# A change to a kernel

A Trainium2 kernel in raw Bass. Each change is traced through the code before it is run; then its result is given, and at the end why.

## The inputs

From the reference program:

~~~python
D_MODEL = 2048
BATCH = 1
SEQ = 256
DEPTH = 2
CHUNK = 64
N_A_LAYERS = DEPTH // 2
N_B_LAYERS = DEPTH - N_A_LAYERS
MEM_LEN = 256
MEM_HEADS = 4
MEM_WIDTH = D_MODEL // 4
MEM_HEAD_DIM = MEM_WIDTH // MEM_HEADS
MAIN_WIDTH = D_MODEL - MEM_WIDTH
SSM_HEAD_DIM = 64
SSM_HEADS = MAIN_WIDTH // SSM_HEAD_DIM
SSM_GROUPS = 4
SSM_STATE = 128
CONV_WIDTH = 4
SSM_CONV_DIM = MAIN_WIDTH + 2 * SSM_GROUPS * SSM_STATE
IN_A_WIDTH = MAIN_WIDTH + SSM_CONV_DIM + SSM_HEADS + MEM_WIDTH
DT_MIN = 1e-3
DT_MAX = 1e-1
ATTN_HEAD_DIM = 64
ATTN_HEADS = MAIN_WIDTH // ATTN_HEAD_DIM
KV_HEADS = 4
WINDOW = 128
WINDOW_CHUNKS = WINDOW // CHUNK
ROPE_THETA = 10000.0
IN_B_WIDTH = MAIN_WIDTH + MEM_WIDTH
KV_WIDTH = 2 * KV_HEADS * ATTN_HEAD_DIM
PEER_HEADS = 8
PEER_KEYS = 128
PEER_EXPERTS = PEER_KEYS * PEER_KEYS
PEER_QUERY_DIM = 128
PEER_TOPK = 16
PEER_BLOCK = 128
DEEPNORM_ALPHA = (2.0 * DEPTH) ** 0.25
DEEPNORM_BETA = (8.0 * DEPTH) ** -0.25
LN_EPS = 1e-5
RMS_EPS = 1e-5
~~~

The reference program's inputs, by name, type and shape:

~~~text
x: float32 [1, 256, 2048]
mem: float32 [1, 256, 2048]
positions: int32 [1, 256]
w_in_a: float32 [1, 2048, 4632]
conv_w: float32 [1, 4, 2560]
conv_b: float32 [1, 2560]
dt_bias: float32 [1, 24]
a_log: float32 [1, 24]
d_skip: float32 [1, 24]
ssm_norm_g: float32 [1, 1536]
w_kv_shared: float32 [2048, 512]
w_in_b: float32 [1, 2048, 2048]
attn_sinks: float32 [1, 24]
w_mem_kv: float32 [2, 2048, 1024]
w_out: float32 [2, 2048, 2048]
ln_g: float32 [2, 2, 2048]
ln_b: float32 [2, 2, 2048]
peer_wq: float32 [2, 2048, 1024]
peer_subkeys: float32 [2, 8, 2, 128, 64]
peer_u: float32 [2, 16384, 2048]
peer_v: float32 [2, 16384, 2048]
~~~

## The kernel

This version passes the check below. Parts that the changes do not touch are left out, as marked.

~~~python
import itertools
import concourse.bass as bass
from concourse import mybir
F32 = mybir.dt.float32
F32R = mybir.dt.float32r
U32 = mybir.dt.uint32
I32 = mybir.dt.int32
BF16 = mybir.dt.bfloat16
ALU = mybir.AluOpType
ACT = mybir.ActivationFunctionType
AX = mybir.AxisListType
P = 128
TOK = 256
NT = TOK // P
D = 2048
KC = D // P
PC = D // 2
RING = 4
QX = 4
CQ = KC // QX
AHEAD = 3
# ... lines 22 to 31 left out
PEER_H = 8
KEYS = 128
TOPK = 16
UNITS = NT * PEER_H
PITCH = TOK + 4
LPAD = CONV_W - 1
ALPHA = 4.0 ** 0.25
EPS = 1e-5
NEG = -3.0e38
MASKED = -1.0e30
S_MEM, S_INA, S_OUT, S_WQ, S_EXP, S_INB = 16, 36, KC, PEER_H, KEYS, 20
# ... lines 43 to 47 left out
P_V0 = P_U0 + 2 * S_EXP
P_INB = P_V0 + 2 * S_EXP
# ... lines 50 to 52 left out
P_V1 = P_U1 + 2 * S_EXP
P_END = P_V1 + 2 * S_EXP
T_MEM = 0
T_INA = T_MEM + S_MEM
T_WQ0 = T_INA + S_INA
T_U0 = T_WQ0 + S_WQ
T_INB = T_U0 + S_EXP
T_WQ1 = T_INB + S_INB
T_U1 = T_WQ1 + S_WQ
R_SINK, R_DTB, R_ALOG, R_END = 0, 24, 48, 72
C_CONVW = R_END
C_CONVB = C_CONVW + XBC_C * CONV_W
C_DSKIP = C_CONVB + XBC_C
C_NORMG = C_DSKIP + MC
C_LN = C_NORMG + MC
# ... lines 68 to 74 stand in the diff
NS = 64
ND = TOK - NS
PAIRS = PEER_H * TOPK // 2
SLOTS = 3
BODY = 4
TRIPS_E = S_EXP // BODY
HEAD_TRIPS = 16
REP_TRIP = 7
WIDE = 8
SPREAD0, SPREAD_END = HEAD_TRIPS * BODY // WIDE, S_EXP // WIDE
QUADS = ND // 4
Q_TRIP = QUADS // (SPREAD_END - SPREAD0)
Q_PIECE = (2, 4, 7, 10, 12, 15)
DOT_PIECE = (2, 5, 8, 10, 13, 15)
GATE_SLAB = tuple((p + 1) // 2 - 1 for p in Q_PIECE)
# ... lines 90 to 100 stand in the diff
SLAB_TRIG, SLAB_VTR, SLAB_SIN, SLAB_ROPE, SLAB_KDUP = 2, 4, 4, 5, 8
ROPES = 2 + MC
def rope_chunk(n):
    return n if n < 2 else n + 2
def ropes_at(k):
    return (0, 1) if k == SLAB_ROPE else (k - SLAB_ROPE + 1,) if SLAB_ROPE < k < SLAB_ROPE + ROPES - 1 else ()
class Chain:
    def __init__(self, eng, sem, settled=None):
        self.settled = settled
        self.eng, self.sem, self.n, self.loop = eng, sem, 0, None
    def value(self):
        if self.loop is None:
            return self.n
        i, start, per, base = self.loop
        return (i - start) * per + (base + self.n)
    def mark(self, ins):
        ins.then_inc(self.sem, 1)
        self.n += 1
# ... lines 119 to 126 left out
    def link(self, ins):
        self.mark(ins)
        self.sync()
# ... lines 130 to 132 left out
    def leave(self, trips):
        _, _, per, base = self.loop
        assert self.n == per, self.n
        self.loop, self.n = None, base + per * trips
def build(nc, dram):
# ... lines 138 to 152 left out
    arena = sb("arena", [P, S_EXP * TOK], F32)
# ... lines 154 to 158 left out
    hring = sb("hring", [P, BODY, ND], F32)
    act_at = at[0]
    act_t = sb("act_t", [P, 2, ND], F32)
    act = sb("act", [P, 2, 2 * TOK], F32R)
    act_l, act_h = act[:, :, 0:TOK], act[:, :, TOK:2 * TOK]
    ffn_dup, ffn_l, ffn_h = act[:, :, 0:NS], act[:, :, NS:NS + ND], act[:, :, NS + ND:NS + 2 * ND]
    hot_at = act_at - (BODY - HOUT) * ND * 4
    at[0] = max(at[0], hot_at + 2 * 2 * 4 * P * 4)
    hot = sb("hot", [P, 2, 2, 4, P], F32, offset=hot_at)
    sel_t = sb("sel_t", [P, 2, ND], F32)
    cross = sb("cross", [P, TOK], F32R)
    iota = sb("iota", [P, P], F32)[:, :]
    par = sb("par", [P, PAR], F32)
    idx = sb("idx", [P, PAIRS], U32)
    hid = sb("hid", [P, PAIRS], F32)
    ident_r = sb("ident_r", [P, P], F32R)[:, :]
# ... lines 175 to 180 stand in the diff
            n *= k
        assert off + n <= S_EXP * TOK
        v = arena[:, off:off + n]
        if dt is not F32:
            v = v.bitcast(dt)
        names = "abcd"[:len(shape)]
        if len(shape) == 1:
            return v
        return v.rearrange(f"p ({' '.join(names)}) -> p {' '.join(names)}",
                           **{c: k for c, k in zip(names[1:], shape[1:])})
    psc = nc.psum_tensor("ps", [P, 8, 512], F32)
    ctxs.append(psc)
    ps = psc.__enter__()
    proj = A(0, S_INA, PITCH)
# ... lines 195 to 229 left out
    xn = A(0, NT, D)
    xt = A(4096, KC, TOK)
    lnst = A(20200, NT, 4, 6)
    lnmv = A(20300, NT, 8)
    qt = A(8192, PEER_H, TOK)
    subk = A(10240, PEER_H, KEYS)
    sc = A(12288, UNITS, 2, KEYS)
    sw = A(16384, 2, 2, KEYS)
    top_v = A(16896, 2, TOPK)
    top_i = A(16928, 2, TOPK, dt=U32)
    top_f = A(16960, 2, TOPK)
    cand = A(16992, 2, TOPK, TOPK)
    best_v = A(17504, TOPK)
    best_i = A(17520, 3, TOPK, dt=U32)
    best_f = A(17568, 2, TOPK)
# ... lines 245 to 251 stand in the diff
    gate_of = A(KEPT * ND, S_EXP - KEPT, ND)
    gbuf = [A(S_EXP * ND + j * D, D) for j in range(SLOTS)]
    xrep = A(S_EXP * ND + SLOTS * D, D)
    vacc, y_tile, low_t = xrep, xrep, gbuf[0]
    gate_s = sel_t[:, 0, 0:PAIRS]
    gate_t = par[:, R_DTB:R_DTB + ND]
    raw_full = [sem(f"raw_full{j}") for j in range(RING)]
    hi_ready, lo_ready, piece_used = sem("hi_ready"), sem("lo_ready"), sem("piece_used")
    evac_done, cross_out, fold_done = sem("evac_done"), sem("cross_out"), sem("fold_done")
    consts_in, l0_in, subk_in, l1_in = (sem(n) for n in ("consts_in", "l0_in", "subk_in", "l1_in"))
    memx_in = [sem(f"memx_in{q}") for q in range(QX)]
    eps_set, ident_loaded = sem("eps_set"), sem("ident_loaded")
    xh_ready, x_ready = sem("xh_ready"), sem("x_ready")
    vtr_ready, vn_ready, spill_done = sem("vtr_ready"), sem("vn_ready"), sem("spill_done")
# ... lines 266 to 282 left out
    var_ready, std_ready, rstd_ready = sem("var_ready"), sem("std_ready"), sem("rstd_ready")
    xn0_ready, xn1_ready = sem("xn0_ready"), sem("xn1_ready")
# ... lines 285 to 292 left out
    h_loaded = [sem(f"h_loaded{j}") for j in range(BODY)]
# ... lines 294 to 300 left out
    slot_free, vacc_ready = sem("slot_free"), sem("vacc_ready")
    gs_ready, hid_ready, hidg_ready = sem("gs_ready"), sem("hid_ready"), sem("hidg_ready")
    low_moved, up_moved = sem("low_moved"), sem("up_moved")
# ... lines 304 to 312 left out
    def normalised(layer, g):
        return sum(2 if swa else 1 for swa, _ in (ATT[0] + ATT[1])[:ATT0[layer] + g + 1])
# ... lines 315 to 320 left out
    def _(sp):
        def piece(src, row, p, j, first=False):
            if not first:
# ... lines 324 to 333 left out
        piece(w_in, 0, 0, 0, first=True)
# ... lines 335 to 337 left out
        piece(w_in, 1, 1, 1, first=True)
        load_x("memT", 3)
        piece(w_in, 2, 2, 2, first=True)
        piece(w_in, 3, 3, 3, first=True)
        for dst, name in ((iota, "iota"), (par[:, C_CONVW:C_COLS], "cols")):
            sp.dma_start(dst, dram[name]).then_inc(consts_in, 16)
        sp.dma_start(par[:, 0:R_END], dram["rows"].partition_broadcast(P)).then_inc(consts_in, 16)
# ... lines 345 to 354 left out
        def experts(layer, u0, v0):
            row0 = layer * 2 * S_EXP
# ... lines 357 to 359 left out
            def v_piece(k, n, j):
                sp.wait_ge(lo_ready, k * 2 + (v0 + n - (RING - 1)))
                sp.dma_start(raw[:, j, :], v_in[k + (layer * S_EXP + n // 2), :, n % 2, :]).then_inc(raw_full[j], 16)
# ... lines 363 to 365 left out
            def u_trip(i, stored=()):
                for j in range(BODY):
                    for n in (2 * j, 2 * j + 1):
                        piece(u_in, i * (2 * BODY) + (row0 + n), i * (2 * BODY) + (u0 + n), n % RING)
                    if j in stored:
                        store(i * BODY + (j - 3), j + 1)
            with sp.Fori(0, HEAD_TRIPS) as i:
                u_trip(i)
            u_trip(HEAD_TRIPS, stored=(3,))
            with sp.Fori(HEAD_TRIPS + 1, TRIPS_E) as i:
                u_trip(i, stored=range(BODY))
            for n in range(RING):
                v_piece(0, n, n)
            for k in range(S_EXP - 3, S_EXP):
                store(k, k)
            def v_trip(i, loaded=False, begun=0):
                for j in range(begun // 2, BODY):
                    if loaded:
                        sp.wait_ge(act_ready, i * BODY + (layer * (S_EXP - KEPT) - KEPT + j - BODY + 1))
                        sp.dma_start(hring[:, j, :], h_dram[i * BODY + j, :, :]).then_inc(h_loaded[j], 16)
                    for n in (2 * j, 2 * j + 1):
                        v_piece(i * BODY, n, n % RING)
            v_trip(0, begun=RING)
            for j in range(HOUT):
                sp.wait_ge(h_stored[j], 16 * (layer + 1) * ((S_EXP - KEPT) // HOUT))
            for j in range(BODY):
                sp.dma_start(hring[:, j, :], h_dram[KEPT + j, :, :]).then_inc(h_loaded[j], 16)
            with sp.Fori(1, HEAD_TRIPS + 1) as i:
                v_trip(i)
            with sp.Fori(HEAD_TRIPS + 1, TRIPS_E) as i:
                v_trip(i, loaded=True)
        experts(0, P_U0, P_V0)
        for n in range(RING):
            piece(w_in, P_INB - 4 * S_EXP + n, P_INB + n, n)
        stream(w_in, P_INB - 4 * S_EXP + RING, P_INB + RING, RING)
# ... lines 401 to 406 left out
        stream(w_in, P_INB - 4 * S_EXP + 2 * RING, P_INB + 2 * RING, 2 * (S_INB + S_OUT + S_WQ) - 2 * RING)
# ... lines 408 to 414 left out
    def _(act):
        own = Chain(act, act_own)
        def hi(p, j, first=False):
            if first:
                act.wait_ge(raw_full[j], 16)
            else:
                act.wait_ge(piece_used, p - (RING - 1))
                act.wait_ge(raw_full[j], raw_count(p, j))
            nc.scalar.activation(wh[:, j, :], raw[:, j, :], ACT.Copy).then_inc(hi_ready, 1)
        def raw_count(p, j):
            return (p - j) * (16 // RING) + 16
        def ahead(p0):
            for n in range(AHEAD):
                hi(p0 + n, n)
        def t_stage(p0, t0, n, evac, lead_first=False, done=0, beside=None):
            def close(k, bank, *pieces):
                take_side(p0, k, bank)
                for q, j in pieces[:1]:
                    hi(q, j)
                act.wait_ge(fold_done, k + (t0 + 1))
                evac(k, bank)
                for q, j in pieces[1:]:
                    hi(q, j)
            for j in range(done, RING):
                hi(p0 + j, j, first=lead_first)
# ... lines 440 to 450 left out
        def take_side(p0, k, bank, n=TOK):
# ... lines 452 to 457 left out
        def n_stage(p0, n, source):
            with act.Fori(0, n // 2) as i:
                for s in range(2):
                    for e in range(2):
                        hi(i * RING + (p0 + 2 * s + e), 2 * s + e)
# ... lines 463 to 470 left out
        def attention(layer):
            n0 = ATT0[layer]
            def exps(g, swa):
                s = (n0 + g) % 3
                act.wait_ge(negm_ready, n0 + g + 1)
                for u in range(4):
                    keys = with_sink(s, u) if swa else ssb[:, s, u, :]
                    last = nc.scalar.activation(keys, keys, ACT.Exp,
                                                bias=asm[:, s, 1, u:u + 1], accum_out=asm[:, s, 2, u:u + 1])
# ... lines 480 to 484 left out
            for i in range(len(groups) + 3):
# ... lines 486 to 489 left out
                    act.wait_ge(pt_ready, g + 1)
                    if i - 2 >= 2:
                        act.wait_ge(o_ready, g - 1)
                    n = 3 * P if groups[i - 2][0] else 2 * TOK
                    nc.scalar.activation(pt[:, g % 2, :, 0:n], ps[:, 4:6, 0:n], ACT.Copy).then_inc(pt_evac, 1)
                if 0 <= i - 3 < len(groups):
                    g = n0 + i - 3
                    swa, c = groups[i - 3]
                    act.wait_ge(o_ready, g + 1)
                    if swa:
                        nc.scalar.activation(cat[:, c, :], ps[:, 6 + g % 2, 0:TOK], ACT.Copy,
                                             scale=1.0 / ALPHA).then_inc(o_evac, 1)
                    else:
                        nc.scalar.activation(cat[:, MC + 2 * c:MC + 2 * c + 2, :],
# ... lines 504 to 525 stand in the diff
                act.wait_ge(xtr_ready, 8 * n + b + 1)
                for c in (2 * b, 2 * b + 1):
                    gain, shift = C_LN + 2 * n * KC + c, C_LN + (2 * n + 1) * KC + c
                    nc.scalar.activation(xt[:, c, :], ps[:, b, (c % 2) * TOK:(c % 2 + 1) * TOK], ACT.Identity,
                                         bias=par[:, shift:shift + 1], scale=par[:, gain:gain + 1])\
                        .then_inc(xta_ready, 1)
                if n < 3:
                    act.wait_ge(xta_ready, 8 * n + 2 * (q + 1))
                    act.wait_ge(xtd_ready, 8 * n + 2 * (q + 1))
                    nc.scalar.activation(xh[:, q * CQ:(q + 1) * CQ, :], xt[:, q * CQ:(q + 1) * CQ, :],
                                         ACT.Copy).then_inc(xh_ready, 1)
        def experts(layer, u0, v0, t0):
            def gelu(k, j):
                j %= 2
                act.wait_ge(fold_done, k + (t0 + 1))
                kept = not isinstance(k, int) or k < KEPT
                if not kept:
                    stores = layer * ((S_EXP - KEPT) // HOUT) + (k - KEPT) // HOUT
# ... lines 544 to 552 left out
            def gate_rows(q):
                act.wait_ge(onehot_ready, q + (layer * QUADS + 1))
                for t in range(4):
                    row1 = hot[:, q % 2, 0, t, :]
                    nc.scalar.activation(row1, row1, ACT.Copy,
                                         scale=gate_t[:, 4 * q + t:4 * q + t + 1])\
# ... lines 559 to 562 left out
            def trip(i, slabs, first=False, spread=False, spread_first=False, exp_at=None, final=False):
                for s in range(slabs):
                    if s == exp_at:
                        softmax_exp()
                    ahead = [] if final and s == slabs - 1 else [2 * s + 2, 2 * s + 3]
                    if first and s == 0:
                        ahead = [0, 1, 2, 3]
                    else:
                        take_side(u0, i * slabs + (s - 1), (s - 1) % 2, ND)
                    for n in ahead[:-1]:
                        hi(i * (2 * slabs) + (u0 + n), n % RING)
                    if not (first and s == 0):
                        gelu(i * slabs + (s - 1), s - 1)
                    for n in ahead[-1:]:
                        hi(i * (2 * slabs) + (u0 + n), n % RING)
# ... lines 578 to 585 left out
            trip(0, BODY, first=True)
# ... lines 587 to 589 left out
            with act.Fori(1, HEAD_TRIPS - 1) as i:
                trip(i, BODY)
            trip(HEAD_TRIPS - 1, BODY, exp_at=2)
            for w in range(2):
                act.wait_ge(selt_ready, layer * 3 + w + 1)
                nc.scalar.activation(sel_t[:, w, :], ps[:, 2 + w, NS:TOK], ACT.Copy).then_inc(selt_evac, 1)
            act.wait_ge(selt_ready, layer * 3 + 3)
            nc.scalar.activation(gate_t, ps[:, 6, NS:TOK], ACT.Copy).then_inc(selt_evac, 1)
# ... lines 598 to 600 left out
            take_side(u0, S_EXP - 1, 1, ND)
            gelu(S_EXP - 1, S_EXP - 1)
            gates_out(QUADS - 1)
            def v_trip(i, kept):
                for s in range(2):
                    for e in range(2):
                        hi(i * RING + (v0 + 2 * s + e), 2 * s + e)
                    if kept:
                        source = h_kept[:, i * 2 + s, :]
                    else:
                        act.wait_ge(act_ready, i * 2 + (layer * (S_EXP - KEPT) - KEPT + s + 1))
                        source = act_t[:, s, :]
                    nc.scalar.activation(ffn_h[:, s, :], source, ACT.Copy).then_inc(acth_ready, 1)
                    nc.scalar.activation(ffn_dup[:, s, :], source[:, 0:NS], ACT.Copy).then_inc(dup_ready, 1)
# ... lines 615 to 618 left out
            last = S_EXP // 2 - 2
# ... lines 620 to 623 left out
            act.wait_ge(slot_free, 2 * PAIRS * (layer + 1))
            nc.scalar.activation(low_t[0:NS, :], vacc[NS:P, :], ACT.Copy).then_inc(low_moved, 1)
            for i in range(last, S_EXP // 2):
                v_trip(i, False)
        high_quarter(0, 0)
        hi(P_MEM, 0, first=True)
        high_quarter(0, 1)
        high_quarter(0, 2)
        hi(P_MEM + 1, 1, first=True)
        high_quarter(0, 3)
        hi(P_MEM + 2, 2, first=True)
        hi(P_MEM + 3, 3, first=True)
# ... lines 636 to 651 left out
        own.mark(nc.scalar.activation(dts[:, 2, :], dts[:, 1, :], ACT.Exp, scale=-1.0))
        nc.scalar.activation(dts[:, 4, 0:24], par[:, R_ALOG:R_ALOG + 24], ACT.Exp).then_inc(dte_ready, 1)
        own.sync()
        nc.scalar.activation(dts[:, 3, :], dts[:, 2, :], ACT.Ln, bias=1.0).then_inc(dtl_ready, 1)
# ... lines 656 to 667 left out
        for h in range(SSM_HEADS):
            s = h % 2
            act.wait_ge(row_ready, h + 1)
            if h >= 2:
                act.wait_ge(m_ready, h - 1)
            bias = (dts[:, 7, h:h + 1], dts[:, 8, h:h + 1], dts[:, 7, 24 + h:25 + h])
            for b in range(3):
                ins = nc.scalar.activation(ex[:, s, b * P:(b + 1) * P], ps[:, 6 + s, b * P:(b + 1) * P], ACT.Exp,
                                           bias=bias[b])
                if b < 2:
                    own.mark(ins)
                else:
                    ins.then_inc(ex_ready, 1)
        for g in range(GROUPS):
            act.wait_ge(y_done, MC)
            if g >= 2:
                act.wait_ge(ms_ready, g - 1)
# ... lines 685 to 691 stand in the diff
        act.wait_ge(o_evac, 2)
        n_stage(P_OUT0, S_OUT, lambda i, s: cat[:, i * 2 + s, :])
        norm(0, P_WQ0, P_WQ0)
        t_stage(P_WQ0, T_WQ0, S_WQ, copy_out(lambda k: qt[:, k, :]), done=AHEAD)
        experts(0, P_U0, P_V0, T_U0)
        norm(1, P_INB, P_INB)
        def beside_inb(k):
            if k == SLAB_SIN:
                act.wait_ge(trig_in, 1)
                nc.scalar.activation(cs[:, :, :], ang[:, 0:2, :], ACT.Sin).then_inc(cossin_ready, 1)
            if k == SLAB_VTR + 1:
                act.wait_ge(vtr1_ready, 1)
                nc.scalar.activation(vn1_mid[0:64, :], ps[0:64, 7, 0:TOK], ACT.Copy).then_inc(vn1_ready, 1)
                nc.scalar.activation(vn1[:, :, :], ps[:, 6, :].rearrange("p (a b) -> p a b", a=2), ACT.Copy)\
# ... lines 706 to 712 left out
        t_stage(P_INB, T_INB, S_INB, copy_out(lambda k: proj1[:, k, :]), done=AHEAD, beside=beside_inb)
# ... lines 714 to 717 left out
        t_stage(P_WQ1, T_WQ1, S_WQ, copy_out(lambda k: qt[:, k, :]), done=AHEAD)
# ... lines 719 to 721 left out
    def _(pe):
# ... lines 723 to 728 left out
        def slab_t(piece, slab, par_, s4, first=False, x_from=None, then=None, lone=False, t0=0):
            if not first:
# ... lines 731 to 749 left out
        def t_stage(p0, t0, n, x_count):
            lead = t0 == 0
            for s in range(2):
                if lead and s == 1:
                    pe.wait_ge(ident_ready, 1)
                slab_t(p0 + 2 * s, t0 + s, s, s, first=lead, x_from=QX * (x_count - 1) if s == 0 else None,
# ... lines 756 to 789 left out
        def slab_v(piece, chunk, dup, s):
            pe.wait_ge(actl_ready, chunk + 1)
            pe.wait_ge(dup_ready, dup)
            both, a_h, a_l = act[:, s, 0:2 * NS], ffn_h[:, s, NS:ND], ffn_l[:, s, NS:ND]
            for e in range(2):
                j = 2 * s + e
                pe.wait_ge(lo_ready, piece + (e + 1))
                for q in range(2):
                    w_hi, w_lo = (w[:, j, q * 512:(q + 1) * 512] for w in (wh, wl))
                    split, whole = ps[:, 2 * e + q, :], ps[:, 4 + 2 * e + q, :]
                    mm(split, both, w_hi, False, False, skip_group_check=True)
                    mm(split, both, w_lo, False, False, skip_group_check=True)
                    mm(whole, a_h, w_hi, False, False, skip_group_check=True)
                    mm(whole, a_h, w_lo, False, False, skip_group_check=True)
                    last = mm(whole, a_l, w_hi, False, False, skip_group_check=True)
                last.then_inc(piece_used, 1)
        def v_stage(layer, p0, c0):
            with pe.Fori(0, S_EXP // 2) as i:
# ... lines 808 to 820 stand in the diff
                                                   xn[:, t, (2 * b + c) * P:(2 * b + c + 1) * P], ident)
                last.then_inc(xtr_ready, 1)
        def attention(layer):
            n0, groups = ATT0[layer], ATT[layer]
            def scores(g):
                swa, c = groups[g]
                s = (n0 + g) % 2
                if g >= 2:
                    pe.wait_ge(negm_ready, n0 + g - 1)
                for r in range(2):
                    if swa:
                        rows = slice(64 * r, 64 * r + 64)
                        q, k = proj1[rows, 4 + c, :], kdup[rows, 2 * c // (ATT_HEADS // KV_HEADS), :]
                        mm(ps[:, 2 * s + r, 0:LATE], q[:, P:TOK], k[:, TOK - LATE:TOK], True, True)
# ... lines 835 to 882 left out
        def experts(layer, u0, v0, t0):
            pe.wait_ge(subk_in, 32 * (layer + 1))
            pe.wait_ge(evac_done, t0)
            for b in range(UNITS // 4):
                if b == 3:
                    pe.wait_ge(sc_evac, 4 * layer + 1)
                for u4 in range(4):
                    u = 4 * b + u4
                    t, h = u // PEER_H, u % PEER_H
                    for half in range(2):
                        rows = slice(64 * half, 64 * half + 64)
                        last = mm(ps[:, 2 + 2 * (b % 3) + half, u4 * P:(u4 + 1) * P],
# ... lines 895 to 905 left out
            def trip(i, slabs, first=False, spreads=False):
                for s in range(slabs):
# ... lines 908 to 912 left out
                    slab_t(i * (2 * slabs) + (u0 + 2 * s), i * slabs + (t0 + s), s % 2, s, then=then,
                           lone=first and s == 0, t0=NS)
            def replicate(values):
                mm(ps[:, 7, 0:P], rep, values, True, True).then_inc(rep_ready, 1)
            trip(0, BODY, first=True)
            pe.wait_ge(sc_evac, 4 * (layer + 1))
            for b in range(4):
                for c in range(4):
                    for r in range(2):
                        last = mm(ps[r * NS:(r + 1) * NS, 2 + b, c * P:(c + 1) * P], xt[:, 4 * b + c, 0:NS], ident,
                                  True, True)
                last.then_inc(xr_ready, 1)
            with pe.Fori(1, REP_TRIP) as i:
                trip(i, BODY)
            pe.wait_ge(sidx_ready, layer + 1)
            replicate(idx_f)
            with pe.Fori(REP_TRIP, HEAD_TRIPS) as i:
                trip(i, BODY)
# ... lines 931 to 945 left out
            pe.wait_ge(evac_done, t0 + S_EXP - 1)
            inject(0)
            fold(t0 + S_EXP - 1, 1, NS)
# ... lines 949 to 952 left out
            pe.wait_ge(evac_done, t0 + S_EXP)
            inject(1)
            v_stage(layer, v0, (layer + 1) * S_OUT + layer * S_EXP)
# ... lines 956 to 1072 left out
        n_stage(2, P_OUT1, S_OUT + S_EXP, S_OUT)
# ... lines 1074 to 1078 left out
    def _(pool):
        def gather(rows_of, n, j):
            if n >= SLOTS:
                pool.wait_ge(slot_free, n - (SLOTS - 1))
# ... lines 1083 to 1085 left out
        for layer in range(2):
            base = 2 * PAIRS * layer
            pool.wait_ge(evac_done, (T_U0, T_U1)[layer])
            nc.gpsimd.memset(xx[:, :, :, 0:NS].bitcast(F32), 0.0).then_inc(xz_ready, 1)
            pool.wait_ge(xz_ready, layer + 1)
            pool.wait_ge(idx_ready, layer + 1)
            for j in range(PAIRS):
                gather(u_rows, base + j, j)
            for j in range(PAIRS):
                gather(v_rows, base + PAIRS + j, j)
                if j == SLOTS - 1:
                    pool.wait_ge(slot_free, base + PAIRS)
                    nc.gpsimd.memset(vacc[NS:P, :], 0.0).then_inc(vacc_ready, 1)
                    pool.wait_ge(vacc_ready, layer + 1)
    @block.vector
    def _(dve):
        own = Chain(dve, dve_own, dve_settled)
        v = nc.vector
        def lo(p, j):
            dve.wait_ge(hi_ready, p + 1)
            v.tensor_tensor(wl[:, j, :], raw[:, j, :], wh[:, j, :].bitcast(F32), ALU.subtract).then_inc(lo_ready, 1)
        def ahead(p0):
            for n in range(AHEAD):
                lo(p0 + n, n)
        def split_t(p0, n, done=0):
            if done:
                for j in range(done, RING):
                    lo(p0 + j, j)
            with dve.Fori(1 if done else 0, 2 * n // RING) as i:
                for j in range(RING):
                    lo(i * RING + (p0 + j), j)
# ... lines 1117 to 1119 left out
        def low_quarter(src, n, q):
            part = slice(q * CQ, (q + 1) * CQ)
            dve.wait_ge(xh_ready, QX * n + q + 1)
            v.tensor_tensor(xl[:, part, :], src[:, part, :], xh[:, part, :].bitcast(F32), ALU.subtract)\
                .then_inc(x_ready, 1)
        def act_low(src, chunk, low_of, high_of):
            dve.wait_ge(acth_ready, chunk + 1)
            v.tensor_tensor(low_of, src, high_of.bitcast(F32), ALU.subtract).then_inc(actl_ready, 1)
        def split_n(p0, c0, n, source):
            with dve.Fori(0, n // 2) as i:
                for s in range(2):
                    for e in range(2):
                        lo(i * RING + (p0 + 2 * s + e), 2 * s + e)
                    act_low(source(i, s), i * 2 + (c0 + s), act_l[:, s, :], act_h[:, s, :])
        def attention(layer):
            n0, groups = ATT0[layer], ATT[layer]
            def top(g):
# ... lines 1137 to 1140 left out
                if swa:
                    sink = par[:, R_SINK + 2 * c:R_SINK + 2 * c + 2].unsqueeze(2).broadcast_to([P, 2, 2])
# ... lines 1143 to 1146 left out
                if swa:
                    mask = rcon[:, 3 * P:].unsqueeze(1).broadcast_to([P, 2, SEEN])
                    own.link(v.scalar_tensor_tensor(out=flat[:, :, LATE_AT:EARLY_SINK], in0=ps[:, bank:bank + 2, 0:SEEN],
                                                    scalar=64 ** -0.5, in1=mask, op0=ALU.mult, op1=ALU.add))
                    of = mx.rearrange("p (a b) -> p b a", a=2)
                    own.mark(v.tensor_reduce(of[:, 1, :], flat[:, :, LATE_SINK:EARLY_AT], AX.X, ALU.max))
                    own.link(v.tensor_reduce(of[:, 0, :], flat[:, :, EARLY_AT:EARLY_SINK + 1], AX.X, ALU.max))
                else:
                    own.link(v.tensor_scalar(flat, ps[:, bank:bank + 2, :], MEM_D ** -0.5, None, ALU.mult))
                    own.link(v.tensor_reduce(mx, ssb[:, s, :, :], AX.X, ALU.max))
                v.tensor_scalar(negm, mx, -1.0, None, ALU.mult).then_inc(negm_ready, 1)
            def normalise(g):
# ... lines 1159 to 1163 left out
                own.link(v.reciprocal(den, den))
# ... lines 1165 to 1171 left out
                                ALU.mult).then_inc(pn_ready, 1)
            top(0)
            for g in range(len(groups)):
                if g + 1 < len(groups):
                    top(g + 1)
                normalise(g)
        def att_own(layer, g):
            n = 1 + 2 * SSM_HEADS
            for l, groups in enumerate(ATT):
                for k, (swa, _) in enumerate(groups):
                    n += 3
                    if (l, k) == (layer, g):
                        return n
        def norm(n, p_end, p_next):
# ... lines 1186 to 1194 stand in the diff
                    own.mark(v.bn_stats(out=lnst[:, 1, q, :], in_=ps[:, 4 + q, :]))
                if n % 2:
                    dve.wait_ge(up_moved, n - 1 + half + 1)
                    upper = y_tile[NS:P, half * PC:(half + 1) * PC]
                    own.link(v.tensor_tensor(upper, upper, ps[NS:P, 2 * half:2 * half + 2, :].rearrange("p a b -> p (a b)"),
                                             ALU.add))
                for q in (2 * half, 2 * half + 1):
                    own.mark(v.bn_stats(out=lnst[:, 0, q, :],
                                        in_=y_tile[:, q * 512:(q + 1) * 512] if n % 2 else ps[:, q, :]))
            own.sync()
            for t in range(NT):
# ... lines 1206 to 1221 stand in the diff
                for c in (2 * b, 2 * b + 1):
                    gain, shift = C_LN + 2 * n * KC + c, C_LN + (2 * n + 1) * KC + c
                    v.tensor_scalar(xt[:, c, :], ps[:, b, (c % 2) * TOK:(c % 2 + 1) * TOK], par[:, gain:gain + 1],
                                    par[:, shift:shift + 1], ALU.mult, ALU.add).then_inc(xtd_ready, 1)
                if n < 3 and q >= 1:
                    low_quarter(xt, n + 2, q - 1)
# ... lines 1228 to 1247 stand in the diff
            def dot():
                j = next(at_dot)
                if j == 0:
                    dve.wait_ge(xr_evac, 4 * (layer + 1))
                rows_u = gathered(2 * PAIRS * layer + j)
                v.scalar_tensor_tensor(out=rows_u, in0=rows_u, scalar=1.0, in1=xrep, op0=ALU.mult, op1=ALU.mult,
                                       accum_out=hid[:, j:j + 1]).then_inc(slot_free, 1)
            def unit(i):
                head, tail = i < UNITS, i > 0
                lows = UNIT_LOWS[i] if head else (1, 1, 1, 1, 1, 0, 0)
                dots = UNIT_DOTS[i] if head else (0,) * 7
                done = slice((i - 1) * TOPK, i * TOPK)
                def fill(gap):
                    low(lows[gap])
                    for _ in range(dots[gap]):
# ... lines 1263 to 1276 left out
                if tail:
                    own.mark(v.tensor_copy(best_f, best_i[:, 1:3, :]))
                    own.mark(v.tensor_scalar(sel[:, 2, done], best_v, best_v[:, 0:1], None, ALU.subtract))
# ... lines 1280 to 1297 left out
                if head:
                    own.mark(v.tensor_tensor(cand[:, 0], top_v[:, 0, :].unsqueeze(2).broadcast_to([P, TOPK, TOPK]),
                                             top_v[:, 1, :].unsqueeze(1).broadcast_to([P, TOPK, TOPK]), ALU.add))
# ... lines 1301 to 1303 left out
                if tail:
                    own.mark(v.tensor_reduce(sel[:, 0:2, done], pairs, AX.X, ALU.add))
# ... lines 1306 to 1308 left out
                if head:
# ... lines 1310 to 1312 left out
                    if i == PEER_H:
                        v.scalar_tensor_tensor(out=idx_f, in0=sel[:, 0, 0:P], scalar=float(KEYS), in1=sel[:, 1, 0:P],
                                               op0=ALU.mult, op1=ALU.add).then_inc(sidx_ready, 1)
# ... lines 1316 to 1318 left out
            for i in range(UNITS + 1):
                if i == PEER_H + 2:
                    dve.wait_ge(rep_ready, 2 * layer + 1)
                    if layer:
                        dve.wait_ge(gath_in[(2 * PAIRS - 1) % SLOTS], 16 * ((2 * PAIRS - 1) // SLOTS + 1))
                    own.mark(v.tensor_scalar(idx[0:NS, :], ps[0:NS, 7, 0:PAIRS], float(layer * KEYS * KEYS), None, ALU.add))
                    own.sync()
                    v.tensor_scalar(idx[NS:P, :], ps[NS:P, 7, PAIRS:2 * PAIRS], float(layer * KEYS * KEYS), None,
                                    ALU.add).then_inc(idx_ready, 1)
# ... lines 1328 to 1330 left out
            low(1)
            dve.wait_ge(ge_ready, layer + 1)
            gates = sel[:, 2, :].rearrange("p (u k) -> p u k", k=TOPK)
            own.mark(v.tensor_reduce(gsm[:, 0, :], gates, AX.X, ALU.add))
            low(1)
            own.sync()
            own.link(v.tensor_scalar(gsm[:, 0, :], gsm[:, 0, :], ALPHA, None, ALU.mult))
            own.mark(v.reciprocal(gsm[:, 1, :], gsm[:, 0, :]))
            low(1)
            own.sync()
            v.tensor_tensor(gates, gates, gsm[:, 1, :].unsqueeze(2).broadcast_to([P, UNITS, TOPK]),
# ... lines 1342 to 1358 left out
            for i in range(SPREAD_END - SPREAD0):
                for n in range(2 * WIDE):
                    low(1)
# ... lines 1362 to 1367 left out
            assert next(at_piece) == 2 * S_EXP and next(at_dot) == PAIRS
            dve.wait_ge(slot_free, PAIRS * (2 * layer + 1))
            v.tensor_copy(gsm_s, iota[:, 0:1]).then_inc(hid_ready, 1)
            dve.wait_ge(rep_ready, 2 * layer + 2)
            dve.wait_ge(onehot_ready, (layer + 1) * QUADS)
            own.mark(v.tensor_copy(gate_s[0:NS, :], ps[0:NS, 7, 0:PAIRS]))
            own.sync()
            v.tensor_copy(gate_s[NS:P, :], ps[NS:P, 7, PAIRS:2 * PAIRS]).then_inc(gs_ready, 1)
# ... lines 1376 to 1380 left out
            for k in range(S_EXP):
                s = k % 2
                n = layer * (S_EXP - KEPT) + k - KEPT
                source = h_kept[:, k, :] if k < KEPT else act_t[:, s, :]
                if k >= KEPT:
                    dve.wait_ge(h_loaded[k % BODY], 16 * (n // BODY + 1))
                    dve.wait_ge(actl_ready, c0 + k - 1)
                    v.tensor_tensor(source, hring[:, k % BODY, :], gate_of[:, k - KEPT, :],
                                    ALU.mult).then_inc(act_ready, 1)
                for e in range(2):
                    lo(v0 + 2 * k + e, (2 * k + e) % RING)
                if k >= KEPT:
                    dve.wait_ge(act_ready, n + 1)
                act_low(source, c0 + k, ffn_l[:, s, :], ffn_h[:, s, :])
                if k == ACC_FROM:
                    dve.wait_ge(hidg_ready, layer + 1)
                    dve.wait_ge(gs_ready, layer + 1)
                    own.link(v.tensor_tensor(hid[:, :], hid[:, :], gate_s, ALU.mult))
                    dve.wait_ge(vacc_ready, layer + 1)
                due = min(PAIRS, max(0, k + 1 - ACC_FROM) * PAIRS // (ACC_TO - ACC_FROM + 1))
                for j in range(done, due):
                    m = PAIRS * (2 * layer + 1) + j
                    rows_v = gathered(m)
                    dve.wait_ge(slot_free, m)
# ... lines 1405 to 1413 stand in the diff
        dve.wait_ge(ident_loaded, 16)
        v.tensor_copy(ident_r, ident_in).then_inc(ident_ready, 1)
        low_quarter(in_raw, 0, 2)
        lo(P_MEM + 1, 1)
        low_quarter(in_raw, 0, 3)
        lo(P_MEM + 2, 2)
        lo(P_MEM + 3, 3)
        with dve.Fori(1, 2 * S_MEM // RING) as i:
            for j in range(RING):
                lo(i * RING + (P_MEM + j), j)
        dve.wait_ge(dtwh_ready, 3)
        v.tensor_tensor(dtw_r[:, 0:KC, 1, :], dtw[:, :, :], dtw_r[:, 0:KC, 0, :].bitcast(F32), ALU.subtract).then_inc(dtw_ready, 1)
        low_x(in_raw, 1)
        own.mark(v.memset(lcon[:, 2, :], 1.0 / (GC * P)))
# ... lines 1428 to 1433 left out
        own.mark(v.tensor_scalar(par[:, C_NORMG:C_NORMG + MC], par[:, C_NORMG:C_NORMG + MC], 1.0 / ALPHA, None, ALU.mult))
# ... lines 1435 to 1444 left out
        own.link(v.tensor_tensor(row(0), dt_l, par[:, R_DTB:R_DTB + 24].unsqueeze(1).broadcast_to([P, NT, 24]), ALU.add))
        own.link(v.tensor_tensor(row(0), row(0), dt_h, ALU.add))
        own.link(v.tensor_scalar(dts[:, 9, :], dts[:, 0, :], -1.0, None, ALU.mult))
# ... lines 1448 to 1450 left out
        with dve.Fori(0, 4) as i:
            own.enter(i, 0, FIVE * CONV_W)
            dve.wait_ge(evac_done, i * FIVE + (T_INA + FIVE))
            for k in range(CONV_W):
                own.sync()
                for m in range(FIVE):
                    c = i * FIVE + m
                    src = proj[:, c, k:k + TOK]
                    wk = par[:, bass.ds(c * CONV_W + (C_CONVW + k), 1)]
                    if k == 0:
                        own.mark(v.tensor_scalar(xc[:, c, :], src, wk, par[:, bass.ds(c + C_CONVB, 1)],
                                                 ALU.mult, ALU.add))
                    else:
                        own.mark(v.scalar_tensor_tensor(out=xc[:, c, :], in0=src, scalar=wk, in1=xc[:, c, :],
                                                        op0=ALU.mult, op1=ALU.add))
                for j in (2 * k, 2 * k + 1):
                    lo(i * (2 * BODY) + (P_INA + 2 * XBC_C + j), j % RING)
# ... lines 1468 to 1472 left out
        own.link(v.tensor_tensor(dts[:, 5, :], dts[:, 11, :], dts[:, 3, :], ALU.add))
        own.link(v.tensor_scalar(dts[:, 4, 24:48], dts[:, 4, 0:24], -1.0, None, ALU.mult))
# ... lines 1475 to 1477 left out
        v.tensor_tensor(adt_r[:, 1, :], dts[:, 6, :], adt_r[:, 0, :].bitcast(F32), ALU.subtract).then_inc(adtr_ready, 1)
# ... lines 1479 to 1487 left out
        for b in range(6):
            dve.wait_ge(xst_ready, b + 1)
            for t in range(NT):
                ins = v.tensor_tensor(
# ... lines 1492 to 1503 left out
        def gate_y(c):
            dve.wait_ge(y_ready, 2 * c + 2)
            own.link(v.scalar_tensor_tensor(out=cat[:, c, :], in0=xc[:, c, :],
                                            scalar=par[:, C_DSKIP + c:C_DSKIP + c + 1], in1=ps[:, c % 2, 0:TOK],
                                            op0=ALU.mult, op1=ALU.add))
# ... lines 1509 to 1520 left out
        for g in range(GROUPS):
            dve.wait_ge(rms_ready, g + 1)
            own.link(v.reciprocal(nrm[:, g, :], nrm[:, g, :]))
            for c in range(g * GC, (g + 1) * GC):
                ins = v.scalar_tensor_tensor(out=cat[:, c, :], in0=cat[:, c, :],
                                             scalar=par[:, C_NORMG + c:C_NORMG + c + 1], in1=nrm[:, g, :],
# ... lines 1527 to 1534 left out
        split_t(P_WQ0, S_WQ, done=AHEAD)
        experts(0, P_U0, P_V0, S_OUT)
        norm(1, P_INB, P_INB)
        both, turns, wide = ang[:, 0:2, :], ang[:, 4:6, :], ang[:, 6:8, :]
        angle = ang[:, 3, :].unsqueeze(1).broadcast_to([P, 2, TOK])
        def trig(part):
            if part == 0:
                dve.wait_ge(l1_in, 64)
                own.link(v.tensor_copy(ang[:, 2, :], posi))
                own.link(v.tensor_scalar(ang[:, 3, :], ang[:, 2, :], par[:, C_FREQ:C_FREQ + 1], None, ALU.mult))
                own.mark(v.tensor_scalar(ang[:, 4, :], ang[:, 3, :], 0.15915494309189535, 0.25, ALU.mult, ALU.add))
                own.link(v.tensor_scalar(ang[:, 5, :], ang[:, 3, :], 0.15915494309189535, 0.0, ALU.mult, ALU.add))
            if part == 1:
                own.link(v.tensor_scalar(wide, turns, 12582912.0, None, ALU.add))
                own.link(v.tensor_scalar(turns, wide, -12582912.0, None, ALU.add))
                own.link(v.scalar_tensor_tensor(out=wide, in0=turns, scalar=-6.28125, in1=angle,
                                                op0=ALU.mult, op1=ALU.add))
            if part == 2:
                own.link(v.scalar_tensor_tensor(out=wide, in0=turns, scalar=-0.0019350051879882812, in1=wide,
                                                op0=ALU.mult, op1=ALU.add))
                own.link(v.scalar_tensor_tensor(out=both, in0=turns, scalar=-3.019916050561733e-07, in1=wide,
                                                op0=ALU.mult, op1=ALU.add))
                own.mark(v.tensor_scalar(ang[:, 0, :], ang[:, 0, :], 1.5707963267948966, 3.1415925, ALU.add, ALU.min))
                own.link(v.tensor_scalar(ang[:, 1, :], ang[:, 1, :], 0.0, 3.1415925, ALU.add, ALU.min))
                v.tensor_scalar(both, both, -3.1415925, None, ALU.max).then_inc(trig_in, 1)
        def rope(n):
# ... lines 1561 to 1564 left out
            own.link(v.tensor_tensor(rtmp[:, n % 2, 0, :], proj1[:, c, :], cs[:, 0, :], ALU.mult))
            dve.wait_ge(rot_ready, n + 1)
            own.link(v.tensor_tensor(rtmp[:, n % 2, 1, :], ps[:, 2 + n % 2, 0:TOK], cs[:, 1, :], ALU.mult))
            v.tensor_tensor(proj1[:, c, :], rtmp[:, n % 2, 0, :], rtmp[:, n % 2, 1, :], ALU.add).then_inc(rope_done, 1)
        for p in range(AHEAD, 2 * S_INB):
            lo(P_INB + p, p % RING)
# ... lines 1571 to 1578 left out
        split_n(P_OUT1, S_OUT + S_EXP, S_OUT, lambda i, s: cat[:, i * 2 + s, :])
        norm(2, P_WQ1, P_WQ1)
        split_t(P_WQ1, S_WQ, done=AHEAD)
        experts(1, P_U1, P_V1, 2 * S_OUT + S_EXP)
# ... lines 1583 to 1586 left out
def shape_constants():
# ... lines 1588 to 1605 left out
    rows_rep = (k[:, None] == k[None, :] % NS)
# ... lines 1607 to 1610 left out
def kernel(x, mem, positions, w_in_a, conv_w, conv_b, dt_bias, a_log, d_skip, ssm_norm_g, w_kv_shared, w_in_b,
# ... lines 1612 to 1644 left out
    arrays = {
# ... lines 1646 to 1651 left out
        "subk": np.asarray(peer_subkeys).transpose(0, 2, 4, 1, 3).reshape(2, P, PEER_H, KEYS),
# ... lines 1653 to 1660 left out
    dram["h"] = nc.dram_tensor("h_scratch", (S_EXP, P, ND), F32, kind="Internal").ap()
# ... lines 1662 to 1666 left out
~~~

## The check

Each version is built for the chip and then run in the instruction-level simulator with its race detector on. The run must end, and the outputs must be finite and agree with the reference within bounds. A version can fail by a data race, a semaphore race, a deadlock, NaN or inf, wrong values, a read of memory that it has not written, or a refusal by the build. The simulator fills memory that was never written with NaN and refuses most reads of bytes that still belong to an earlier tile.

## Change 1, to the kernel above

~~~diff
--- before.py
+++ after.py
@@ -68,7 +68,8 @@
 C_FREQ = C_LN + 4 * 2 * KC
 C_COLS = C_FREQ + 1
 R_EPS = C_COLS
-PAR = R_EPS + 2
+R_SPARE, R_EPSLN = R_EPS + 1, R_EPS + 2
+PAR = R_EPS + 3
 K_IDENT, K_IOTA, K_TRI, K_STRICT = 0, 128, 256, 384
 K_ROT, K_DUP, K_MASK = 512, 640, 896
 K_COLS = K_MASK + 512
@@ -90,11 +91,12 @@
 HOUT = 2
 KEPT = HEAD_TRIPS * BODY
 assert Q_TRIP == len(Q_PIECE) and QUADS * 4 == ND
-UNIT_LOWS = [(1, 1, 1, 1, 1, 1, 0)] * PEER_H + [(1, 1, 1, 1, 1, 2, 1), (1, 2, 1, 2, 1, 2, 1)] * (PEER_H // 2)
+UNIT_LOWS = [(1, 1, 1, 1, 1, 1, 0)] * PEER_H + [(1, 1, 1, 1, 1, 1, 1), (1, 2, 1, 2, 1, 1, 1)] * (PEER_H // 2 - 2) + [(1, 1, 1, 1, 1, 2, 1), (1, 2, 1, 2, 1, 2, 1)] * 2
 UNIT_DOTS = [(0,) * 7] * (PEER_H + 2) + [(0, 0, 0, 0, 0, 0, 1)] + [(0, 0, 1, 0, 1, 0, 1)] * 5
-assert sum(map(sum, UNIT_LOWS)) == 2 * (HEAD_TRIPS - 1) * BODY
+assert UNITS // 4 + sum(map(sum, UNIT_LOWS)) == 2 * (HEAD_TRIPS - 1) * BODY
 assert sum(map(sum, UNIT_DOTS)) + len(DOT_PIECE) * (SPREAD_END - SPREAD0) == PAIRS
 ACC_FROM, ACC_TO = 2, 119
+XN_PARTS = ((0, 1), (1, 2), (2, 4))
 LATE, SEEN = TOK - 64, TOK - 64 + P
 LATE_SINK, EARLY_SINK = 0, SEEN + 1
 LATE_AT, EARLY_AT = 1, 1 + LATE
@@ -175,6 +177,7 @@
     ident = ident_r.bitcast(F32)
     assert at[0] <= nc.sbuf_usable_end, at[0]
     epsc = par[:, R_EPS:R_EPS + 1]
+    eps_ln = par[:, R_EPSLN:R_EPSLN + 1]
     def A(off, *shape, dt=F32):
         n = 1
         for k in shape:
@@ -245,7 +248,7 @@
     pick = A(17600, 2 * TOPK, TOPK)
     sel = A(18112, 3, UNITS * TOPK)
     gsm = A(18880, 2, UNITS)
-    gsm_s = par[:, R_EPS + 1:R_EPS + 2]
+    gsm_s = par[:, R_SPARE:R_SPARE + 1]
     rep = A(18944, P)
     idx_f = A(19072, P)
     h_kept = A(0, KEPT, ND)
@@ -504,22 +507,23 @@
                                              ps[:, 6 + g % 2, :].rearrange("p (a b) -> p a b", a=2),
                                              ACT.Copy, scale=1.0 / ALPHA).then_inc(o_evac, 1)
         def norm(n, p_end, p_next):
-            if n < 3:
-                ahead(p_next)
-            if n % 2:
-                for half in range(2):
+            for j in range(AHEAD - 1) if n < 3 else ():
+                hi(p_next + j, j)
+            for half in range(2):
+                if half and n < 3:
+                    hi(p_next + AHEAD - 1, AHEAD - 1)
+                if n % 2:
                     act.wait_ge(piece_used, p_end - 1 + half)
                     nc.scalar.activation(y_tile[NS:P, half * PC:(half + 1) * PC],
                                          ps[0:NS, 2 * half:2 * half + 2, :].rearrange("p a b -> p (a b)"),
                                          ACT.Copy).then_inc(up_moved, 1)
             act.wait_ge(var_ready, n + 1)
-            nc.scalar.activation(lnmv[:, :, 2:3], lnmv[:, :, 1:2], ACT.Sqrt, bias=epsc,
-                                 scale=ALPHA * ALPHA).then_inc(std_ready, 1)
+            nc.scalar.activation(lnmv[:, :, 2:3], lnmv[:, :, 1:2], ACT.Sqrt, bias=eps_ln).then_inc(std_ready, 1)
             act.wait_ge(rstd_ready, n + 1)
-            for b in (0, 2):
-                summed = (y_tile[:, b * 512:(b + 2) * 512] if n % 2
-                          else ps[:, b:b + 2, :].rearrange("p a b -> p (a b)"))
-                nc.scalar.activation(xn[:, 0, b * 512:(b + 2) * 512], summed,
+            for b, e in XN_PARTS:
+                summed = (y_tile[:, b * 512:e * 512] if n % 2
+                          else ps[:, b:e, :].rearrange("p a b -> p (a b)"))
+                nc.scalar.activation(xn[:, 0, b * 512:e * 512], summed,
                                      ACT.Identity, bias=lnmv[:, 0, 4:5], scale=lnmv[:, 0, 3:4]).then_inc(xn0_ready, 1)
             for q in range(QX):
                 b = 2 * q
@@ -685,7 +689,7 @@
             nc.scalar.activation(ysq[:, g % 2, :, :], cat[:, g * GC:(g + 1) * GC, :], ACT.Square).then_inc(ysq_ready, 1)
             act.wait_ge(ms_ready, g + 1)
             if g == 0:
-                act.wait_ge(eps_set, 1)
+                act.wait_ge(eps_set, 2)
             nc.scalar.activation(nrm[:, g, :], ps[:, 2 + g % 2, 0:TOK], ACT.Sqrt, bias=epsc).then_inc(rms_ready, 1)
         attention(0)
         act.wait_ge(cat_ready, 1)
@@ -808,13 +812,11 @@
                 for s in range(2):
                     slab_v(i * RING + (p0 + 2 * s), i * 2 + (c0 + s), i * 2 + (layer * S_EXP + s + 1), s)
         def to_dims(n):
-            pe.wait_ge(xn0_ready, 2 * n + 1)
-            pe.wait_ge(xn1_ready, 2 * n + 1)
             for b in range(8):
-                if b == 2:
-                    pe.wait_ge(xn0_ready, 2 * n + 2)
-                if b == 4:
-                    pe.wait_ge(xn1_ready, 2 * n + 2)
+                for k, (first, _) in enumerate(XN_PARTS):
+                    if b == first:
+                        pe.wait_ge(xn0_ready, len(XN_PARTS) * n + k + 1)
+                        pe.wait_ge(xn1_ready, len(XN_PARTS) * n + k + 1)
                 for c in range(2):
                     for t in range(NT):
                         last = nc.tensor.transpose(ps[:, b, c * TOK + t * P:c * TOK + (t + 1) * P],
@@ -1186,9 +1188,6 @@
             if n < 3:
                 lo(p_next, 0)
                 lo(p_next + 1, 1)
-            if n % 2:
-                dve.wait_ge(low_moved, n // 2 + 1)
-                own.mark(v.tensor_tensor(y_tile[0:NS, :], vacc[0:NS, :], low_t[0:NS, :], ALU.add))
             for half in range(2):
                 dve.wait_ge(piece_used, p_end - 1 + half)
                 for q in (2 * half, 2 * half + 1):
@@ -1206,16 +1205,15 @@
                 own.mark(v.bn_aggr(out=lnmv[:, t, 0:2], in_=lnst[:, t, :, :].rearrange("p a b -> p (a b)")))
             own.sync()
             v.tensor_scalar(lnmv[:, :, 5:6], lnmv[:, :, 0:1], -1.0, None, ALU.mult).then_inc(var_ready, 1)
+            dve.wait_ge(std_ready, n + 1)
+            own.link(v.reciprocal(lnmv[:, :, 3:4], lnmv[:, :, 2:3]))
+            dve.wait_ge(var_ready, n + 1)
+            v.tensor_tensor(lnmv[:, :, 4:5], lnmv[:, :, 5:6], lnmv[:, :, 3:4], ALU.mult).then_inc(rstd_ready, 1)
+            for b, e in XN_PARTS:
+                v.tensor_scalar(xn[:, 1, b * 512:e * 512], ps[:, 4 + b:4 + e, :].rearrange("p a b -> p (a b)"),
+                                lnmv[:, 1, 0:1], lnmv[:, 1, 3:4], ALU.subtract, ALU.mult).then_inc(xn1_ready, 1)
             if n < 3:
                 lo(p_next + 2, 2)
-            dve.wait_ge(std_ready, n + 1)
-            own.link(v.reciprocal(lnmv[:, :, 3:4], lnmv[:, :, 2:3]))
-            own.link(v.tensor_scalar(lnmv[:, :, 3:4], lnmv[:, :, 3:4], ALPHA, None, ALU.mult))
-            dve.wait_ge(var_ready, n + 1)
-            v.tensor_tensor(lnmv[:, :, 4:5], lnmv[:, :, 5:6], lnmv[:, :, 3:4], ALU.mult).then_inc(rstd_ready, 1)
-            for b in (0, 2):
-                v.tensor_scalar(xn[:, 1, b * 512:(b + 2) * 512], ps[:, 4 + b:6 + b, :].rearrange("p a b -> p (a b)"),
-                                lnmv[:, 1, 0:1], lnmv[:, 1, 3:4], ALU.subtract, ALU.mult).then_inc(xn1_ready, 1)
             for q in range(QX):
                 b = 2 * q + 1
                 dve.wait_ge(xtr_ready, 8 * n + b + 1)
@@ -1228,20 +1226,21 @@
             if n < 3:
                 low_quarter(xt, n + 2, QX - 1)
         def experts(layer, u0, v0, c0):
+            at_piece, at_dot = itertools.count(), itertools.count()
+            def low(n):
+                for _ in range(n):
+                    k = next(at_piece)
+                    lo(u0 + k, k % RING)
             for b in range(UNITS // 4):
                 dve.wait_ge(sc_ready, 4 * layer + b + 1)
                 bank = 2 + 2 * (b % 3)
                 v.tensor_copy(sc[:, 4 * b:4 * b + 4, :, :].rearrange("p u t k -> p t u k"),
                               ps[:, bank:bank + 2, :].rearrange("p t (u k) -> p t u k", u=4)).then_inc(sc_evac, 1)
+                low(1)
             dve.wait_ge(sc_evac, 4 * layer + 4)
             s0, s1 = sw[:, 0], sw[:, 1]
             sums, left = (cand[:, k].rearrange("p a b -> p (a b)") for k in range(2))
             pairs = pick.rearrange("p (w k) a -> p w k a", w=2)
-            at_piece, at_dot = itertools.count(), itertools.count()
-            def low(n):
-                for _ in range(n):
-                    k = next(at_piece)
-                    lo(u0 + k, k % RING)
             def gathered(n):
                 dve.wait_ge(gath_in[n % SLOTS], 16 * (n // SLOTS + 1))
                 return gbuf[n % SLOTS]
@@ -1405,9 +1404,12 @@
                     v.scalar_tensor_tensor(out=vacc, in0=rows_v, scalar=hid[:, j:j + 1], in1=vacc,
                                            op0=ALU.mult, op1=ALU.add).then_inc(slot_free, 1)
                 done = due
+                if k == S_EXP - 2:
+                    dve.wait_ge(low_moved, layer + 1)
+                    own.mark(v.tensor_tensor(y_tile[0:NS, :], vacc[0:NS, :], low_t[0:NS, :], ALU.add))
             assert done == PAIRS
-            dve.wait_ge(slot_free, 2 * PAIRS * (layer + 1))
         v.memset(epsc, EPS).then_inc(eps_set, 1)
+        v.memset(eps_ln, EPS / (ALPHA * ALPHA)).then_inc(eps_set, 1)
         low_quarter(in_raw, 0, 0)
         lo(P_MEM, 0)
         low_quarter(in_raw, 0, 1)
~~~

### Trace

1. The diff, hunk by hunk.
 - Columns: `R_EPSLN` is added at R_EPS+2, PAR grows by one, and `gsm_s` keeps R_EPS+1 under the name `R_SPARE`.
 - `UNIT_LOWS` and its assert change; `XN_PARTS` is added.
 - ACT `norm`: the third `hi` moves, Sqrt takes `eps_ln` without a scale, and the xn part is cut into three pieces.
 - `eps_set` is waited at 2.
 - PE `to_dims`: three waits on each of `xn0_ready` and `xn1_ready`.
 - DVE `norm`: the `low_t` add leaves, the ALPHA multiply goes, xn1 has three pieces, and `lo(p_next + 2)` moves.
 - DVE `experts`: `low(1)` enters the score loop, the add enters at k = 126, the closing `slot_free` wait goes, and a second memset appears.

2. Columns. The "cols" DMA writes `par[:, C_CONVW:C_COLS]`, below R_EPS. `gate_t` covers columns 24 to 215. C_LN is 72+80+20+12+12 = 196, so the epsilon columns lie at 325 and above. Nothing printed overwrites `eps_ln`. Growth is 4 bytes per partition, so no space sum is formed.

3. `eps_ln` is read by ACT in `norm`. Its writer is `v.memset(eps_ln, EPS / (ALPHA * ALPHA)).then_inc(eps_set, 1)`. ACT runs `act.wait_ge(eps_set, 2)` before `attention(0)` and so before `norm(0, ...)`. Two increments exist and 2 needs both, which orders all later ACT reads.

4. The arithmetic. The old value was ALPHA/sqrt(ALPHA²·var + EPS). The new reciprocal is 1/sqrt(var + EPS/ALPHA²), which is equal. The bias, -mean times that, is still formed after `own.link(v.reciprocal(...))`, and `var_ready` is awaited for column 5. A [P,1] fp32 bias is legal on ScalarE.

5. `to_dims` writes PSUM bank b from xn columns 256b to 256b+255. At b=0 the part-0 waits cover columns 0–511 and the reads of banks 0 and 4. At b=1 the columns are already there, but ACT's part 1 reads bank 1; `b == first` with first = 1 waits for 3n+2. At b=2 both counts reach 3n+3, so banks 2, 3, 6, 7 and all columns are done. Banks 4 to 7 come later still. Each norm makes three increments per semaphore, so n=3 ends at 12. For odd n the t=0 source is `y_tile`, and `up_moved` with the adds precedes `var_ready`. No early write remains.

6. ACT `norm` order: `hi(p_next+2)` needs piece_used ≥ p_next-1, and p_end equals p_next in the printed calls that use it. Half 0 waits for p_end-1 and half 1 for p_end, so the `hi` sits between without asking for more. DVE's later `lo(p_next+2)` is behind xn1, but `to_dims`, `std_ready` and `rstd_ready` do not need it. No cycle.

7. The moved add. PAIRS = 64; due at k=119 is 118·64//118 = 64, so accumulation finishes at k=119. ACT copies `vacc[NS:P]` into `low_t` before `v_trip(62)`, after slot_free reaches 128·(layer+1). DVE waits for `low_moved` only at k=126. Can that deadlock? ACT needs `v_trip(61)`, that is chunks 122 and 123, whose `act_ready` comes from DVE k=122 and 123. DVE's `lo` at k=124 already needs ACT's `hi` of trip 62, issued after the copy. It closes.

8. The removed `slot_free` wait also protected DVE's own read of `vacc[0:NS]` after its last accumulate. The VectorE page of the Trainium skill says that the DRAIN does not make a same-engine read-after-write safe, so an ordering is needed. It runs through ACT: the last increment, ACT's `slot_free` wait, `low_moved`, then the DVE wait. The result's readers, `bn_stats` on `y_tile`, come after `own.link` on the upper half, which syncs every earlier mark, the add included. ACT's upper copy uses partitions 64–127, the add 0–63.

9. Piece counts. Units: 8·6 + 2·(7+9) + 2·(8+10) = 116. Plus 4 gives 120 = 2·15·4. The tail adds 5, then 3, then 8·16 = 128, total 256, which meets the assert. The list has 16 entries. `low` and its counters are defined before the score loop.

10. Early `low(1)` in the score loop needs `hi_ready` for u0..u0+3. PE waits `evac_done` at t0 before scoring, so all earlier pieces are used and ACT's first trip can issue `hi` 0 to 3 (piece_used ≥ u0 at most). PE's b=3 waits only for the first evacuation, made before the first `low`. No cycle there.

11. Does an earlier slab race with the score copies? Pieces 0 to 3 allow slabs 0 and 1 while DVE may still read banks 2, 3, 6, 7. Expert slabs overlap the xr matmuls in banks 2–5 and the replicate in bank 7, and the final call is `fold(t0 + S_EXP - 1, 1, NS)`, so they appear to use banks 0 and 1; the slab's bank lines are left out. PE waits for all four `sc_evac` before xr. `gelu` of chunks 0 and 1 goes to arena columns 0 to 383 (xn, already transposed), not to sc at 12288.

12. Do the extra lows run past PE's wait for `sidx_ready`? PE stops after trips 0–6, 56 pieces. DVE raises `sidx_ready` in unit 8, after 4+48 = 52 lows and at most 7 more: 59, last index 58. ACT at slab 28 does `take_side` of slab 27, then `hi(58)` before `gelu(27)`; if slab 27's fold waits for slab 28, index 59 would be blocked but 58 is not. `hi(58)` needs piece_used 55, and 56 are used. The margin is thin but sufficient; the `take_side` body is left out.

13. At unit 10 DVE waits for `rep_ready`. Lows by then are 52+7+9 = 68, above the 56 that PE needs. From unit 12 on the cumulative count equals the old one, so the exp at trip 15 sees the same 126.

14. Forecast: no printed line breaks. The riskiest change is the extra lead of lows against `sidx_ready`, closed by unit 8's row of seven ones and ACT's `for n in ahead[:-1]` before `gelu`. The riskiest access is the moved add, closed by `dve.wait_ge(low_moved, layer + 1)`. A pass is expected, with a hang as the main remaining risk.

Verdict before the run: it passes the check (chance of passing: 86 in 100).

### Result

The version passed the check.

## Why change 1 passed

A near version failed with a data race:

~~~text
PsumBankConflict: PSUM bank conflict (core 0): PE WRITE(ps) and the earlier Activation READ(ps) both use PSUM bank 1, partitions 0-31, and nothing orders them: the earlier instruction is Activation instruction #381 and engine PE is only synchronized with Activation instructions through #380.
Prior Instruction I-1663 : ACT Activation out=[dt.float32@arena_49_set+512:[[32768, 128], [1, 512]]] in=[dt.float32@ps_set+512:[[4096, 128], [1, 512]], dt.float32@arena_49_set+20304:[[32768, 128], [1, 1]], dt.float32@arena_49_set+20303:[[32768, 128], [1, 1]], 0] func=ActivationFunctionType.Identity  update:S[xn0_ready]++1
[cut]
~~~

From that version to this one:

~~~diff
--- before.py
+++ after.py
@@ -815,5 +815,5 @@
             for b in range(8):
                 for k, (first, _) in enumerate(XN_PARTS):
-                    if b == 2 * first:
+                    if b == first:
                         pe.wait_ge(xn0_ready, len(XN_PARTS) * n + k + 1)
                         pe.wait_ge(xn1_ready, len(XN_PARTS) * n + k + 1)
~~~

The fragile place is `to_dims`, where a transpose overwrites PSUM banks that hold the normalisation's own input. In the even norms ACT reads `ps[:, b:e, :]` for parts (0,1), (1,2), (2,4), while PE writes `ps[:, b, ...]` from xn columns 256b to 256b+255. The columns and the banks free up at different rates: part 0 fills columns for b = 0 and 1 but has read bank 0 only.

With `if b == first`, PE waits for 3n+1, 3n+2 and 3n+3 at b = 0, 1 and 2, so every bank is written after its reader.

The near version's `b == 2 * first` puts the waits at b = 0, 2 and 4. That suits the columns, but at b = 1 PE has only part 0. The message names that pair: Activation #381 reads `ps_set+512` (bank 1), while PE is synchronized through #380. Banks 2 and 3 could likewise be written before part 2's read; that was not run.

The rule comes from the message and from the Trainium skill's PSUM page: engines sharing a bank and quadrant need ordering. The older kernel's part 0 read banks 0 and 1 together, and its second `xn0_ready` wait stood at b = 2. The simulator's pass leaves the chip untested.

The trace in hindsight. The forecast was right. Step 5 decided it: it saw that at b = 1 the columns are ready but ACT's part 1 still reads bank 1, and named `b == first` as the closing wait. That is exactly the wait the near version lacked.



The pass settles, for the simulator, step 7's doubt about the `low_moved` wait and step 12's thin margin of last index 58 against `sidx_ready`. Step 11 inferred the slab banks from one `fold` call, and step 12 leaned on an unprinted `take_side` body; both said so.

To carry over. When a read of PSUM is cut into smaller parts and a later matmul or transpose overwrites those banks, place the writer's waits by the banks each part has read as well as by the SBUF columns it has produced.
